# A change to a kernel

A Trainium2 kernel in raw Bass. Each change is traced through the code before it is run; then its result is given, and at the end why.

## The inputs

From the reference program:

~~~python
D_MODEL = 1024
BATCH = 1
SEQ = 256
DEPTH = 2
GRID_W = 64
CTX_LEN = 256
HEAD_DIM = 64
MIX_W = D_MODEL
Q_BLOCK = 128
ROPE_THETA = 10000.0
DIFF_HEADS = MIX_W // 2 // (2 * HEAD_DIM)
DIFF_QK = DIFF_HEADS * 2 * HEAD_DIM
DIFF_V = DIFF_HEADS * 2 * HEAD_DIM
GQA_HEADS = MIX_W // 2 // HEAD_DIM
GQA_KV_HEADS = max(1, GQA_HEADS // 4)
GQA_GROUP = GQA_HEADS // GQA_KV_HEADS
GQA_Q = GQA_HEADS * HEAD_DIM
GQA_KV_W = GQA_KV_HEADS * HEAD_DIM
AB_Q = DIFF_QK + GQA_Q
AB_KV = DIFF_QK + DIFF_V + 2 * GQA_KV_W
AB_OUT = DIFF_V + GQA_Q
WINDOW = 128
WIN_HEADS = MIX_W // 2 // HEAD_DIM
WIN_KV_HEADS = max(1, WIN_HEADS // 4)
WIN_GROUP = WIN_HEADS // WIN_KV_HEADS
WIN_Q = WIN_HEADS * HEAD_DIM
WIN_KV_W = WIN_KV_HEADS * HEAD_DIM
NA_HEADS = MIX_W // 2 // HEAD_DIM
NA_W = NA_HEADS * HEAD_DIM
NA_ROWS_MAX = 8
NA_COLS = 16
CD_Q = WIN_Q + NA_W
CD_KV = 2 * WIN_KV_W + 2 * NA_W
CD_OUT = WIN_Q + NA_W
N_GROUPS = 4
EXPERTS_PER_GROUP = 8
TOP_K_IN_GROUP = 2
MOE_BLOCK = 128
def setup_inputs(seed=0):
    out = dict(first_inputs(seed))
    for name, value in second_inputs(seed + 1).items():
        if name != "x":
            out[name + "_2"] = value
    return out
def setup_inputs(seed=0):
    import zlib
    import numpy as np
    out = dict(_drawn_inputs(seed))
    spreads = {}
    factors = {'mod_b': 5.454,
     'diff_lambda': 7.594,
     'diff_subln_g': 52.28,
     'gqa_qk_g': 63.425,
     'cd_w_out': 4.265,
     'win_sink': 40.815,
     'na_rpb': 51.881,
     'moe_b_group': 64.0,
     'moe_b_router': 54.472,
     'attn_sinks_2': 8.0}
    for name, (base, spread) in spreads.items():
        noise = np.random.default_rng([zlib.crc32(name.encode()), seed]).standard_normal(out[name].shape)
        drawn = base * np.exp(spread * noise) if base else spread * noise
        out[name] = jnp.asarray(drawn.astype(out[name].dtype))
    for name, factor in factors.items():
        out[name] = (out[name] * factor).astype(out[name].dtype)
    return out
~~~

## The kernel

This version passes the check below. Parts that the changes do not touch are left out, as marked.

~~~python
from contextlib import ExitStack
import numpy as np
import concourse.bass as bass
from concourse import mybir
ALU = mybir.AluOpType
ACT = mybir.ActivationFunctionType
AX = mybir.AxisListType
F32 = mybir.dt.float32
I32 = mybir.dt.int32
U32 = mybir.dt.uint32
P = 128
D = 1024
KC = D // P
TS = 256
HD = 64
DEPTH = 2
NE = 32
CAP = 64
FH = 512
RING = 6
NBLK = 48
FFN = 2816
FC = FFN // P
ALPHA = (2.0 * DEPTH) ** 0.25
SCALE = HD ** -0.5
NEG = -1e30
LAM_INIT = 0.2
CONSTS = {}
def build_consts():
    parts, at = [], 0
    def add(name, a):
        nonlocal at
        a = np.asarray(a, np.float32).reshape(P, -1)
        CONSTS[name] = (at, a.shape[1])
        parts.append(a)
        at += a.shape[1]
    p = np.arange(P)
    add("ident", np.eye(P))
    add("ones", np.ones((P, P)))
# ... lines 40 to 44 left out
    add("swap", p[:, None] == other[None, :])
    t = np.arange(TS)
    inv = 10000.0 ** (-np.arange(HD // 4, dtype=np.float32) / np.float32(HD // 4))
    inv = inv.astype(np.float32)
    ang = np.concatenate([(t // 64).astype(np.float32)[:, None] * inv, (t % 64).astype(np.float32)[:, None] * inv], -1)
    cos, sin = np.cos(ang).T, np.sin(ang).T
    add("cos", np.tile(cos, (4, 1)))
    add("sin", np.concatenate([-sin, sin, -sin, sin], 0))
    q = (np.arange(2)[None, :] * P + p[:, None])[:, :, None]
    k = np.arange(TS)[None, None, :]
    add("near", np.where(np.abs(q - k) <= 128, 0.0, NEG))
    col0 = np.clip(q % 64 - 8, 0, 48)
    add("nbhd", np.where((k % 64 >= col0) & (k % 64 < col0 + 16), 0.0, NEG))
    add("swa", np.where((q - k >= 0) & (q - k < 128), k - q, NEG))
    add("causal", np.where(q - k >= 0, k - q, NEG))
    add("iota", np.tile(np.arange(CAP), (P, 1)))
    add("place", np.tile(np.arange(34), (P, 1)))
    add("odd_place", np.tile(np.arange(34) % 2, (P, 1)))
    add("eps_ln", np.full((P, 1), 1e-5))
    add("eps_rms", np.full((P, 1), 1e-6))
    return np.ascontiguousarray(np.concatenate(parts, 1))
CONST_ARRAY = build_consts()
def program(nc, A, out):
    stack = ExitStack()
    with stack:
        def sb(name, shape, dt=F32):
            return stack.enter_context(nc.sbuf_tensor(name, shape, dt))
        sems = {}
        def sem(name):
            if name not in sems:
                sems[name] = stack.enter_context(nc.semaphore(name))
            return sems[name]
        def dram(name, shape, dt=F32):
            return nc.dram_tensor(name, shape, dt, kind="Internal").ap()
        NT = NE + 2
        ring = sb("ring", [P, RING, 4096])
        h = sb("h", [P, 2, KC, TS])
        a = sb("a", [P, 2, KC, TS])
        W = sb("W", [P, 15872])
        cst = sb("cst", [P, CONST_ARRAY.shape[1]])
        cc = sb("cc", [P, KC, 2])
        mods = sb("mods", [P, DEPTH, 6 * KC, 2])
        modb = sb("modb", [P, DEPTH, 6 * KC])
        lng = sb("lng", [P, 4, KC])
        lnb = sb("lnb", [P, 4, KC])
        lng2 = sb("lng2", [P, 4, KC])
        lnb2 = sb("lnb2", [P, 4, KC])
        subg = sb("subg", [P, 1])
        qkg = sb("qkg", [P, 2])
        sinks = sb("sinks", [P, 24])
        convw = sb("convw", [P, DEPTH, 3, 4])
        bgr = sb("bgr", [P, 36])
        neglam = sb("neglam", [P, 4])
        small = sb("small", [P, 64])
        w12 = sb("w12", [P, 2, 4])
        dest_i = sb("dest_i", [P, 2, 4], I32)
        gidx = sb("gidx", [P, 4, 8], U32)
        eidx = sb("eidx", [P, 4, 8], U32)
        sub_i = sb("sub_i", [1, 6, NT], I32)
        np_i = sb("np_i", [1, 1], I32)
        PS = stack.enter_context(nc.psum_tensor("PS", [P, 8, 512], F32))
        Yd = dram("slot_out_dram", [(NBLK + 8) * CAP, D])
        Bd = dram("rpb_dram", [7, 8, 64, 64])
        def C(name):
            o, n = CONSTS[name]
            return cst[:, o:o + n]
        def CR(name, n):
            return C(name).rearrange("p (t k) -> p t k", t=n)
        ident = C("ident")
        def carve(at, *shape):
            n = int(np.prod(shape))
            v = W[:, at:at + n]
            names = "abcd"[:len(shape)]
            if len(shape) > 1:
                v = v.rearrange(f"p ({' '.join(names)}) -> p {' '.join(names)}",
                                **{names[i]: shape[i] for i in range(len(shape) - 1)})
            return v
        tiles = []
        def cols(name, w, n0, n=512):
            tiles.append((name, lambda r, n=n: r[:, 0:KC * n].rearrange("p (c n) -> p c n", c=KC),
                          w[:, n0:n0 + n].rearrange("(c p) n -> p c n", p=P)))
        def rows(name, w, k0, k=512):
            c = k // P
            tiles.append((name, lambda r, c=c: r[:, 0:c * D].rearrange("p (c n) -> p c n", c=c),
                          w[k0:k0 + k, :].rearrange("(c p) n -> p c n", p=P)))
# ... lines 130 to 162 left out
        SEG = [0, seg_start[0], seg_start[1], len(tiles)]
        def slot_of(seq):
            g = 0 if seq < SEG[1] else 1 if seq < SEG[2] else 2
            k = seq - SEG[g]
            return g, seq % RING, k // RING + 1, k
        def loaded(g, slot):
            return sem(f"tile_loaded_{g}_{slot}")
        def moe_loaded(l, slot):
            return sem(f"expert_tile_loaded_{l}_{slot}")
        used = []
        def engine_loop(eng, start, end):
            return nc.Fori(start, end, engines=[eng.engine], hint_back_edge=True)
        class Chain:
            def __init__(self, eng, name):
                self.eng, self.sem, self.n = eng, sem(name), 0
            def __call__(self, ins):
                self.n += 1
                ins.then_inc(self.sem, 1)
                self.eng.wait_ge(self.sem, self.n)
            def mark(self, ins):
                self.n += 1
                ins.then_inc(self.sem, 1)
                return self.n
            def wait(self, n):
                self.eng.wait_ge(self.sem, n)
        stage_count = {}
        def end_stage(eng, name):
            stage_count[name] = stage_count.get(name, 0) + 1
            eng.drain().then_inc(sem("stage_ended"), 1)
            eng.wait_ge(sem("stage_ended"), 4 * stage_count[name])
        MODS_PS = [PS[:, 0, 0:96], PS[:, 7, 0:96]]
        block = stack.enter_context(nc.Block())
        qT = carve(0, 8, 512)
        q1T = carve(0, 8, TS)
        rpbT = carve(2048, 2, 8, TS)
        kT = carve(6144, 6, 512)
        V = carve(9216, 4, 512)
        VS = carve(11264, 4, P)
        TMP = 11776
        sq_b = carve(TMP, 2, 512)
# ... lines 203 to 207 left out
        def proj_list(l):
            L = []
            def feat(tile, m, dst, n, rms=None, rope=False):
                L.append(dict(tile=tile, kind="f", m=m, dst=dst, n=n, rms=rms, rope=rope))
            def toks(tile, c0, n, dst, nt=4):
                for t in range(nt):
                    L.append(dict(tile=tile, kind="t", c0=c0, n=n, tt=t, dst=dst[:, t, 0:n], rms=None, rope=False))
            if l == 0:
                for m in range(4):
                    feat(0, m, qT[:, m, :], 512, None, True)
                for m in range(4):
                    feat(1, m, qT[:, 4 + m, :], 512, 0, True)
# ... lines 220 to 235 left out
        PROJ = [proj_list(0), proj_list(1)]
# ... lines 237 to 254 left out
        def proj2_list():
            L = []
# ... lines 257 to 269 left out
        ATT = TMP
        def att_bufs(at):
            return dict(Sm=carve(at, 2, 512), Pm=carve(at + 1024, 4, 512)[:, :, :], PT=carve(at + 3072, 2, 512))
        def halves(k):
            return slice(HD * k, HD * k + HD)
        def units_of(stage):
            U = []
# ... lines 277 to 333 left out
        UNITS = {s: units_of(s) for s in ("att0", "att1", "att2_0", "att2_1")}
        NO = dict(att0=1, att1=2, att2_0=2, att2_1=2)
        comp_unit = {s: [u for u, x in enumerate(UNITS[s]) for _ in x["comps"]] for s in UNITS}
        def hv(T, c, buf=None):
            b = h if buf is None else buf
            return b[:, :, c, :] if T == 512 else b[:, 0, c, :]
        X = dict(xrow=carve(0, 4, D), xe=carve(4096, KC, CAP), hid=carve(4608, 512), sil=carve(5120, 512),
# ... lines 341 to 343 left out
        R = {}
# ... lines 345 to 353 left out
        def proj_total(L):
            nr, np_ = sum(e["rms"] is not None for e in L), sum(e["rope"] for e in L)
            return dict(mm=len(L), evacuated=len(L), squared=nr, stat=nr, root=nr, normed=nr, rotated=np_, roped=np_)
        def att_total(s):
            u, j = len(UNITS[s]), len(comp_unit[s])
            return dict(scores=j, max=j, exp=j, probs=u, transposed=u, turned=u, pv=u, out=u)
        NORM = dict(mean=1, squared=KC, var=KC, std=1, centred=KC, scaled=KC, normed=KC)
        MIX = dict(NORM, mm=KC, gated=KC, z=KC)
        FAMILIES = {
# ... lines 363 to 373 left out
        def sig(tag, what):
            return sem(f"{family[tag]}_{what}")
        def at(tag, what, v):
            base = 0
            for t, totals in FAMILIES[family[tag]]:
                if t == tag:
                    return sig(tag, what), base + v
                base += totals[what]
        @block.tensor
        def _(pe):
            taken = [0]
            def take(name):
                seq = taken[0]
                assert tiles[seq][0] == name, (tiles[seq][0], name)
                assert len(used) == seq
                g, slot, n, _ = slot_of(seq)
                pe.wait_ge(loaded(g, slot), 16 * n)
                taken[0] += 1
                return tiles[seq][1](ring[:, slot, :])
            def release(s, v):
                used.append((s, v))
            pe.wait_ge(sem("silu_c"), 1)
            def modulation_tile(l, j):
                w = take(f"mod{l}")
                for m in range(4):
                    for c in range(KC):
                        mm = pe.matmul(MODS_PS[l][:, (4 * j + m) * 2:(4 * j + m) * 2 + 2], w[:, c, m * P:m * P + P],
                                       cc[:, c, :], start=(c == 0), stop=(c == KC - 1))
                mm.then_inc(sem("mods_mm"), 1)
                release(sem("mods_mm"), 12 * l + j + 1)
            for j in range(12):
                modulation_tile(0, j)
            end_stage(pe, "pe")
            def project(tag, L, tile_name, x, wide):
                n_rms = n_rope = 0
                w, cur = None, -1
                def stats(g):
                    nonlocal n_rms
                    if g >= 0 and L[g]["rms"] is not None:
                        pe.wait_ge(*at(tag, "squared", n_rms + 1))
                        if n_rms >= 2:
                            pe.wait_ge(*at(tag, "root", n_rms - 1))
                        pe.matmul(PS[:, 4 + n_rms % 2, 0:512], C("mean_h"), sq_b[:, n_rms % 2, :],
                                  start=True, stop=True).then_inc(sig(tag, "stat"), 1)
                        n_rms += 1
                def rotate(g):
                    nonlocal n_rope
                    if g >= 0 and L[g]["rope"]:
                        pe.wait_ge(*at(tag, "evacuated", g + 1))
                        if L[g]["rms"] is not None:
                            pe.wait_ge(*at(tag, "normed", sum(x["rms"] is not None for x in L[:g + 1])))
                        if n_rope >= 2:
                            pe.wait_ge(*at(tag, "roped", n_rope - 1))
                        pe.matmul(PS[:, 6 + n_rope % 2, 0:TS], C("swap"), L[g]["dst"][:, 0:TS],
                                  start=True, stop=True).then_inc(sig(tag, "rotated"), 1)
                        n_rope += 1
                for g, e in enumerate(L):
                    if e["tile"] != cur:
                        w, cur = take(tile_name), e["tile"]
                    if g >= 4:
                        pe.wait_ge(*at(tag, "evacuated", g - 3))
                    for c in range(KC):
                        if e["kind"] == "f":
                            T = e["n"]
                            o = PS[:, g % 4, 0:T]
                            rhs = x[:, :, c, :] if T == 512 else x[:, 0, c, :]
                            if T == 512:
                                o = o.rearrange("p (s t) -> p s t", s=2)
                            mm = pe.matmul(o, w[:, c, e["m"] * P:e["m"] * P + P], rhs,
                                           start=(c == 0), stop=(c == KC - 1))
                        else:
                            tt = e["tt"]
                            mm = pe.matmul(PS[:, g % 4, 0:e["n"]], x[:, tt // 2, c, (tt % 2) * P:(tt % 2) * P + P],
                                           w[:, c, e["c0"]:e["c0"] + e["n"]], start=(c == 0), stop=(c == KC - 1))
                    mm.then_inc(sig(tag, "mm"), 1)
                    if g + 1 == len(L) or L[g + 1]["tile"] != cur:
                        release(*at(tag, "mm", g + 1))
                    stats(g - 1)
                    rotate(g - 2)
                stats(len(L) - 1)
                rotate(len(L) - 2)
                rotate(len(L) - 1)
                end_stage(pe, "pe")
            def attention(stage):
                U, cu = UNITS[stage], comp_unit[stage]
                for i in range(len(U) + 3):
                    if i < len(U):
                        u = U[i]
                        for k, (q, kk) in enumerate(u["comps"]):
                            j = u["j0"] + k
                            if j >= 4:
                                pe.wait_ge(*at(stage, "exp", j - 3))
                            pe.matmul(PS[:, j % 4, 0:u["n"]], q, kk, start=True, stop=True)\
                              .then_inc(sig(stage, "scores"), 1)
                    if 0 <= i - 2 < len(U):
                        v = i - 2
                        u = U[v]
# ... lines 471 to 473 left out
                        for kc in range(u["n"] // P):
                            mm = pe.transpose(PS[:, 4 + v % 2, kc * P:kc * P + P],
                                              UB["Pm"][:, u["j0"] % 4, kc * P:kc * P + P], ident)
                        mm.then_inc(sig(stage, "transposed"), 1)
                    if 0 <= i - 3 < len(U):
                        v = i - 3
                        u = U[v]
                        pe.wait_ge(*at(stage, "turned", v + 1))
                        if v >= NO[stage]:
                            pe.wait_ge(*at(stage, "out", v - NO[stage] + 1))
                        nk = u["n"] // P
                        for kc in range(nk):
                            mm = pe.matmul(PS[u["pb"]:u["pb"] + u["dv"], 6 + v % NO[stage], 0:P], u["v"][kc],
                                           UB["PT"][:, v % 2, kc * P:kc * P + P], start=(kc == 0), stop=(kc == nk - 1))
                        mm.then_inc(sig(stage, "pv"), 1)
                    if stage == "att0" and i % 4 == 3 and i // 4 < 12:
                        modulation_tile(1, i // 4)
                end_stage(pe, "pe")
            UB = att_bufs(ATT)
            def subln():
                for m in range(4):
                    pe.wait_ge(sem("subln_squared"), m + 1)
                    pe.matmul(PS[:, m, :], C("mean_p"), carve(m * 512, 512), start=True, stop=True)\
                      .then_inc(sem("subln_stat"), 1)
                end_stage(pe, "pe")
            def out_proj(tag, tile_name, T, x):
                for g in range(KC):
                    if g % 4 == 0:
                        w = take(tile_name)
                    for c in range(KC):
                        mm = pe.matmul(PS[:, g, 0:T], w[:, c, (g % 4) * P:(g % 4) * P + P], x[:, c, 0:T],
                                       start=(c == 0), stop=(c == KC - 1))
                    mm.then_inc(sig(tag, "mm"), 1)
                    if g % 4 == 3:
                        release(*at(tag, "mm", g + 1))
            def norm(tag, T, per_chunk):
                for c in range(KC):
# ... lines 511 to 522 left out
            def moe(l):
                T = 512 if l == 0 else TS
# ... lines 525 to 551 left out
                def take_tokens():
                    for c in range(KC):
                        for tt in range(nt):
                            mm = pe.matmul(PS[:, 0, c * CAP:c * CAP + CAP], X["xrow"][:, tt, c * P:c * P + P],
                                           X["sel"][:, tt, :], start=(tt == 0), stop=(tt == nt - 1))
                    mm.then_inc(sem(f"x_taken{l}"), 1)
                pe.wait_ge(sem("rows_copied"), 8 if l == 0 else 12)
                pe.wait_ge(sem(f"selected{l}"), 1)
                take_tokens()
                pairs = pe.value_load(np_i[0:1, 0:1], min_val=1, max_val=NE // 2)
                with engine_loop(pe, 0, pairs) as i:
                    for s in range(2):
# ... lines 564 to 569 left out
                        for q in (0, 1):
                            pe.wait_ge(moe_loaded(l, (r0 + 3 * s + q) % RING), loads)
                            pe.sem_inc(sem("pe_step"), 1)
                        with engine_loop(pe, 0, n) as k:
# ... lines 574 to 592 left out
                            pe.sem_inc(sem("pe_step"), 1)
                            pe.wait_ge(moe_loaded(l, (r0 + 3 * s + 2) % RING), loads)
                            pe.sem_inc(sem("pe_step"), 1)
                            for c in range(4):
# ... lines 597 to 623 left out
            for l in range(DEPTH):
# ... lines 625 to 652 left out
                for j in range(6):
                    nm = min(4, FC - 4 * j)
                    for part, nm_ in ((0, f"ffn_gate_{l}"), (1, f"ffn_up_{l}")):
                        w = take(nm_)
                        for m in range(nm):
                            k = 4 * j + m
                            if j and part == 0:
                                pe.wait_ge(*at(tag, "silu", k - 3))
                            if j and part == 1:
                                pe.wait_ge(*at(tag, "hid", k - 3))
                            for c in range(KC):
# ... lines 664 to 666 left out
                            g += 1
                        release(*at(tag, "mm", g))
                end_stage(pe, "pe")
                for j in range(6):
                    nk = min(4, FC - 4 * j)
                    w = take(f"ffn_down_{l}")
                    for c in range(nk):
                        for m in range(KC):
                            mm = pe.matmul(PS[:, m, 0:TS], w[:, c, m * P:m * P + P], hid2[:, 4 * j + c, :],
                                           start=(j == 0 and c == 0), stop=(4 * j + c == FC - 1))
                    mm.then_inc(sem(f"down_{l}"), 1)
                    release(sem(f"down_{l}"), j + 1)
                norm(f"down_{l}", TS, lambda c: KC)
            assert taken[0] == len(tiles)
        @block.scalar
        def _(act):
            link = Chain(act, "act_link")
            loads = [(cst[:, :], A["consts"]), (h[:, 0], A["xT"]), (h[:, 1], A["ctxT"]),
                     (modb[:, :, :], A["mod_bT"]), (lng[:, :, :], A["ln_gT"]), (lnb[:, :, :], A["ln_bT"]),
                     (lng2[:, :, :], A["ln_g2T"]), (lnb2[:, :, :], A["ln_b2T"]), (subg[:, :], A["sublnT"]),
                     (qkg[0:HD, :], A["qkgT"]), (qkg[HD:P, :], A["qkgT"]),
                     (sinks[:, 0:8], A["win_sink"].to_broadcast([P, 8])),
                     (sinks[:, 8:24], A["attn_sinks"].to_broadcast([P, 16])),
                     (convw[:, :, :, :], A["convT"]), (carve(0, 256), A["diff_lambda"].to_broadcast([P, 256]))]
            act.dma_start(small[:, 0:16], A["cT"]).then_inc(sem("c_loaded"), 16)
            for o, i in loads:
                act.dma_start(o, i).then_inc(sem("params"), 16)
            for dr in range(7):
                act.dma_start(Bd[dr], bass.AP(A["na_rpb"].tensor, (dr + 4) * 31 + 15, [[465, 8], [-1, 64], [1, 64]]))\
                   .then_inc(sem("rpb_spread"), 16)
            act.wait_ge(sem("c_loaded"), 16)
            act.activation(cc[:, :, :], small[:, 0:16].rearrange("p (c s) -> p c s", s=2), ACT.Silu)\
               .then_inc(sem("silu_c"), 1)
            act.wait_ge(sem("params"), 16 * len(loads))
            act.wait_ge(sem("lam_dot"), 1)
            act.activation(neglam[:, 1:3], neglam[:, 1:3], ACT.Exp).then_inc(sem("lam_exp"), 1)
            end_stage(act, "act")
            def project(tag, L, dup, rpb=False):
                if rpb:
                    act.wait_ge(sem("rpb_spread"), 16 * 7)
                    for t in range(2):
                        for r in range(2):
                            for kr in range(4):
                                act.dma_start(rpbT[64 * r:64 * r + 64, t, :, 64 * kr:64 * kr + 64],
                                              Bd[kr - (2 * t + r) + 3].rearrange("h q k -> q h k"))\
                                   .then_inc(sem("rpb_loaded"), 16)
                n_rms = 0
                def root(g):
                    nonlocal n_rms
                    if g >= 0 and L[g]["rms"] is not None:
                        act.wait_ge(*at(tag, "stat", n_rms + 1))
                        if n_rms >= 2:
                            act.wait_ge(*at(tag, "normed", n_rms - 1))
                        act.activation(rs_b[:, n_rms % 2, :], PS[:, 4 + n_rms % 2, :], ACT.Sqrt, bias=C("eps_rms"))\
                           .then_inc(sig(tag, "root"), 1)
                        n_rms += 1
                n_sq = 0
                for g, e in enumerate(L):
                    act.wait_ge(*at(tag, "mm", g + 1))
                    act.activation(e["dst"], PS[:, g % 4, 0:e["n"]], ACT.Copy).then_inc(sig(tag, "evacuated"), 1)
                    if e["rms"] is not None:
                        if n_sq >= 2:
                            act.wait_ge(*at(tag, "stat", n_sq - 1))
                        act.wait_ge(*at(tag, "evacuated", g + 1))
                        act.activation(sq_b[:, n_sq % 2, :], e["dst"], ACT.Square).then_inc(sig(tag, "squared"), 1)
                        n_sq += 1
                    root(g - 1)
                root(len(L) - 1)
                kr, kd, n = dup
                nr = sum(e["rope"] for e in L)
                if nr:
                    act.wait_ge(*at(tag, "roped", nr))
                else:
                    act.wait_ge(*at(tag, "evacuated", len(L)))
                for kv in range(2):
                    for i in range(2):
                        act.activation(kd[halves(i), kv, 0:n], kr[halves(kv), 0:n], ACT.Copy)
                end_stage(act, "act")
            def attention(stage):
                U, cu = UNITS[stage], comp_unit[stage]
                B = att_bufs(ATT)
# ... lines 748 to 775 left out
            def subln():
                for m in range(4):
                    act.activation(carve(m * 512, 512), oT[:, m, :], ACT.Square).then_inc(sem("subln_squared"), 1)
                for m in range(4):
                    act.wait_ge(sem("subln_stat"), m + 1)
                    act.activation(carve(2048 + m * 512, 512), PS[:, m, :], ACT.Sqrt, bias=C("eps_rms"))\
                       .then_inc(sem("subln_root"), 1)
                end_stage(act, "act")
            def gated(tag, l, T):
                for g in range(KC):
                    act.wait_ge(*at(tag, "mm", g + 1))
                    if g >= 2:
                        act.wait_ge(*at(tag, "z", g - 1))
                    for s in range(T // TS):
                        ins = act.activation(carve(13824 + (g % 2) * 512 + s * TS, TS), PS[:, g, s * TS:s * TS + TS],
                                             ACT.Copy, scale=mods[:, l, 2 * KC + g, s:s + 1])
                    ins.then_inc(sig(tag, "gated"), 1)
# ... lines 793 to 809 left out
            def moe(l):
                T = 512 if l == 0 else TS
                nt = T // P
                act.dma_start(wgr[:, :, 0:4], A["wgT"][:, l]).then_inc(sem("router_weights"), 16)
                act.dma_start(wgr[:, :, 4:36], A["wrT"][:, l]).then_inc(sem("router_weights"), 16)
                act.dma_start(bgr[:, :], A["bgr"][l:l + 1, :].to_broadcast([P, 36])).then_inc(sem("router_weights"), 16)
                for tt in range(nt):
                    for hf in range(2):
# ... lines 818 to 821 left out
                act.wait_ge(sem("group_max"), l + 1)
                act.activation(R["ge"][:, 0:nt, :], R["ge"][:, 0:nt, :], ACT.Exp).then_inc(sem("group_exp"), 1)
                act.wait_ge(sem("pair_diff"), l + 1)
                act.activation(R["f"][:, 2, 0:nt], R["f"][:, 2, 0:nt], ACT.Exp).then_inc(sem("pair_exp"), 1)
                act.wait_ge(sem("routed"), l + 1)
                def tokens_in():
                    act.activation(X["xe"], PS[:, 0, :].rearrange("p (c t) -> p c t", c=KC), ACT.Copy)\
                       .then_inc(sem(f"x_ready{l}"), 1)
# ... lines 830 to 832 left out
                with engine_loop(act, 0, pairs) as i:
                    for s in range(2):
# ... lines 835 to 837 left out
                        with engine_loop(act, 0, n) as k:
# ... lines 839 to 841 left out
                            act.sem_inc(sem("act_step"), 1)
                            act.activation(X["sil"][CAP:P, :], PS[0:CAP, 2, :], ACT.Silu).then_inc(sem(f"silu{l}"), 1)
                            act.wait_ge(sem(f"x_taken{l}"), j2)
                            act.sem_inc(sem("act_step"), 1)
# ... lines 846 to 874 left out
            for l in range(DEPTH):
# ... lines 876 to 887 left out
                for k in range(FC):
                    j, m = divmod(k, 4)
                    act.wait_ge(*at(tag, "mm", 8 * j + m + 1))
                    if k >= 4:
                        act.wait_ge(*at(tag, "hid", k - 3))
                    act.activation(sg2[:, m, :], PS[:, m, 0:TS], ACT.Silu).then_inc(sig(tag, "silu"), 1)
                end_stage(act, "act")
                norm(f"down_{l}", TS, lng2[:, 2 * l + 1, :], lnb2[:, 2 * l + 1, :])
            act.dma_start(out, h[:, 0]).then_inc(sem("out_stored"), 16)
            act.wait_ge(sem("out_stored"), 16)
        @block.vector
        def _(dve):
            link = Chain(dve, "dve_link")
            dve.wait_ge(sem("params"), 16 * 15)
            lv = carve(0, 4, HD)
            link(dve.tensor_tensor(carve(256, 2, HD), lv[:, 0:4:2, :], lv[:, 1:4:2, :], ALU.mult))
            dve.tensor_reduce(neglam[:, 1:3], carve(256, 2, HD), AX.X, ALU.add).then_inc(sem("lam_dot"), 1)
            dve.wait_ge(sem("lam_exp"), 1)
            link(dve.tensor_tensor(neglam[:, 3:4], neglam[:, 2:3], neglam[:, 1:2], ALU.subtract))
            link(dve.tensor_scalar(neglam[:, 0:1], neglam[:, 3:4], -LAM_INIT, None, ALU.add))
            def take_mods(l):
                dve.wait_ge(sem("mods_mm"), 12 * (l + 1))
                link(dve.tensor_tensor(mods[:, l, :, :], MODS_PS[l].rearrange("p (j s) -> p j s", s=2),
                                       modb[:, l, :].unsqueeze(2).to_broadcast([P, 48, 2]), ALU.add))
                for k in (1, 4):
                    link(dve.tensor_scalar(mods[:, l, k * KC:k * KC + KC, :], mods[:, l, k * KC:k * KC + KC, :],
                                           1.0, None, ALU.add))
            take_mods(0)
            def modulate(l, shift, T, tag=None):
                for c in range(KC):
                    if tag:
                        dve.wait_ge(*at(tag, "normed", c + 1))
                    for s in range(T // TS):
                        dve.tensor_scalar(a[:, s, c, :], h[:, s, c, :], mods[:, l, (shift + 1) * KC + c, s:s + 1],
                                          mods[:, l, shift * KC + c, s:s + 1], ALU.mult, ALU.add)
            modulate(0, 0, 512)
            end_stage(dve, "dve")
            def project(tag, L):
                n_rms = n_rope = 0
                for g, e in enumerate(L):
                    if e["rms"] is not None:
                        dve.wait_ge(*at(tag, "root", n_rms + 1))
                        link(dve.reciprocal(rs_b[:, n_rms % 2, :], rs_b[:, n_rms % 2, :]))
                        dve.scalar_tensor_tensor(out=e["dst"], in0=e["dst"], scalar=qkg[:, e["rms"]:e["rms"] + 1],
                                                 in1=rs_b[:, n_rms % 2, :], op0=ALU.mult, op1=ALU.mult)\
                           .then_inc(sig(tag, "normed"), 1)
                        n_rms += 1
                    if e["rope"]:
                        d = e["dst"][:, 0:TS]
                        b = rp_b[:, n_rope % 2, :]
                        dve.wait_ge(*at(tag, "rotated", n_rope + 1))
                        dve.tensor_tensor(b, PS[:, 6 + n_rope % 2, 0:TS], C("sin"), ALU.mult)
                        link(dve.tensor_tensor(d, d, C("cos"), ALU.mult))
                        dve.tensor_tensor(d, d, b, ALU.add).then_inc(sig(tag, "roped"), 1)
                        n_rope += 1
            def attention(stage):
                U = UNITS[stage]
                B = att_bufs(ATT)
                S8 = lambda base, j: small[:, base + j % 8:base + j % 8 + 1]
                for i in range(len(U) + 1):
                    if i < len(U):
                        u = U[i]
                        n = u["n"]
                        for j in range(u["j0"], u["j1"]):
                            dve.wait_ge(*at(stage, "scores", j + 1))
                            src = PS[:, j % 4, 0:n]
                            if u["mask"]:
                                if j >= 2:
                                    dve.wait_ge(*at(stage, "exp", j - 1))
                                mk, mn, mul = u["mask"]
# ... lines 958 to 963 left out
                    if i >= 1:
                        pu = U[i - 1]
                        for j in range(pu["j0"], pu["j1"]):
                            dve.wait_ge(*at(stage, "exp", j + 1))
                            if pu["sink"] is not None:
                                link(dve.tensor_tensor(S8(16, j), S8(16, j), S8(24, j), ALU.add))
                            got_sum = link.mark(dve.reciprocal(S8(32, j), S8(16, j)))
                    if i < len(U):
                        link.wait(got_max)
                        for j in range(u["j0"], u["j1"]):
                            if u["sink"] is not None:
                                link(dve.tensor_scalar(S8(0, j), S8(0, j), SCALE, u["sink"], ALU.mult, ALU.max))
                                dve.tensor_scalar(S8(8, j), S8(0, j), -1.0, None, ALU.mult).then_inc(sig(stage, "max"), 1)
                            else:
                                dve.tensor_scalar(S8(8, j), S8(0, j), -SCALE, None, ALU.mult).then_inc(sig(stage, "max"), 1)
                    if i >= 1:
                        link.wait(got_sum)
                        n, j = pu["n"], pu["j0"]
                        p = B["Pm"][:, j % 4, 0:n]
                        if not pu["diff"]:
                            dve.tensor_scalar(p, p, S8(32, j), None, ALU.mult).then_inc(sig(stage, "probs"), 1)
                        else:
                            scaled = link.mark(dve.tensor_scalar(S8(40, j + 1), S8(32, j + 1), neglam[:, 0:1], None, ALU.mult))
                            done = link.mark(dve.tensor_scalar(p, p, S8(32, j), None, ALU.mult))
                            link.wait(done)
                            dve.scalar_tensor_tensor(out=p, in0=B["Pm"][:, (j + 1) % 4, 0:n], scalar=S8(40, j + 1), in1=p,
                                                     op0=ALU.mult, op1=ALU.add).then_inc(sig(stage, "probs"), 1)
                if stage == "att0":
                    take_mods(1)
                end_stage(dve, "dve")
            def subln():
                for m in range(4):
                    dve.wait_ge(sem("subln_root"), m + 1)
                    r = carve(2048 + m * 512, 512)
                    link(dve.reciprocal(r, r))
                    link(dve.scalar_tensor_tensor(out=oT[:, m, :], in0=oT[:, m, :], scalar=subg[:, 0:1], in1=r,
                                                  op0=ALU.mult, op1=ALU.mult))
                    dve.tensor_scalar(oT[:, m, :], oT[:, m, :], 1.0 - LAM_INIT, None, ALU.mult)
                end_stage(dve, "dve")
            def residual(tag, T, gated):
                for g in range(KC):
                    if gated:
                        dve.wait_ge(*at(tag, "gated", g + 1))
                        o = carve(13824 + (g % 2) * 512, T)
                    else:
                        dve.wait_ge(*at(tag, "mm", g + 1))
                        o = PS[:, g, 0:T]
                    if T == 512:
                        o = o.rearrange("p (s t) -> p s t", s=2)
                    dve.scalar_tensor_tensor(out=hv(T, g), in0=hv(T, g), scalar=ALPHA, in1=o, op0=ALU.mult, op1=ALU.add)\
                       .then_inc(sig(tag, "z"), 1)
# ... lines 1015 to 1028 left out
            def moe(l):
                T = 512 if l == 0 else TS
# ... lines 1031 to 1078 left out
                def running(src):
                    link(dve.memset(R["cum"][:, 0:16], 0.0))
                    link(dve.memset(R["cum2"][:, 0:16], 0.0))
                    link(dve.tensor_copy(R["cum"][:, 16:48], src))
                    x, y = R["cum"], R["cum2"]
                    for sh in (1, 2, 4, 8, 16):
                        link(dve.tensor_tensor(y[:, 16:48], x[:, 16:48], x[:, 16 - sh:48 - sh], ALU.add))
                        x, y = y, x
                    return x[:, 16:48]
# ... lines 1088 to 1094 left out
                def over_places(x):
                    return x.unsqueeze(1).to_broadcast([P, NT, NE])
# ... lines 1097 to 1147 left out
                def place_first(k, tt):
                    return dve.tensor_scalar(X["sel"][:, tt, :], C("iota"), R["dd"][:, 0, tt:tt + 1], None, ALU.is_equal)
                def place_second(tt):
                    return dve.scalar_tensor_tensor(out=X["sel"][:, tt, :], in0=C("iota"), scalar=R["dd"][:, 1, tt:tt + 1],
                                                    in1=X["sel"][:, tt, :], op0=ALU.is_equal, op1=ALU.add)
# ... lines 1153 to 1274 left out
        def _(pool):
            link = Chain(pool, "pool_link")
            def idle(n):
                for _ in range(n):
                    end_stage(pool, "pool")
            def moe(l):
                T = 512 if l == 0 else TS
                nt = T // P
                for s in range(2):
                    pool.sem_inc(sem(f"y_stored{l}_{s}"), 32)
                pool.sem_inc(sem(f"y_copied{l}"), 1)
                pool.sem_inc(sem(f"w13_done{l}"), 1)
                pool.sem_inc(sem(f"w2_done{l}"), 1)
                end_stage(pool, "pool")
                pool.wait_ge(sem("y_all"), l + 1)
                for tt in range(nt):
                    b = tt % 2
                    if tt >= 2:
                        pool.wait_ge(sem(f"moe{l}_back"), 2 * (tt - 1))
                    for k, y in enumerate((X["y1"], X["y2"])):
                        pool.indirect_dma_start(out=y[:, b, :], out_offset=None, in_=Yd[0:NBLK * CAP, :],
                                                in_offset=bass.IndirectOffsetOnAxis(ap=dest_i[:, k, tt:tt + 1], axis=0))\
                            .then_inc(sem(f"y_gathered{l}_{b}"), 16)
                end_stage(pool, "pool")
            idle(4)
            pool.memset(carve(0, 2 * D), 0.0).then_inc(sem("zero_rows"), 1)
            pool.wait_ge(sem("zero_rows"), 1)
            for b in range(NBLK * CAP // 256):
                pool.dma_start(Yd[b * 256:b * 256 + 256, :].rearrange("(p r) n -> p (r n)", p=P), carve(0, 2 * D))\
                    .then_inc(sem("blocks_zeroed"), 16)
            pool.wait_ge(sem("blocks_zeroed"), 16 * (NBLK * CAP // 256))
            idle(1)
            moe(0)
            idle(3)
            moe(1)
            idle(2 * 6)
        @block.sync
        def _(sp):
            def load(seq):
                g, slot, n, k = slot_of(seq)
                name, view, src = tiles[seq]
                sp.dma_start(view(ring[:, slot, :]), src).then_inc(loaded(g, slot), 16)
            def expert(l, s, e, r0):
                for k, w in enumerate(("moe_w1", "moe_w3", "moe_w2")):
                    c = 4 if k == 2 else KC
                    if isinstance(e, int):
                        src = A[w][l, e].rearrange("(c p) n -> p c n", c=c)
                    else:
                        src = A[w][l, bass.ds(e, 1)].rearrange("a (c p) n -> p (a c) n", c=c)
                    yield k, ring[:, (r0 + 3 * s + k) % RING, :].rearrange("p (c n) -> p c n", c=c), src
            sp.wait_ge(sem("c_loaded"), 16)
            for g in range(3):
                for seq in range(SEG[g], SEG[g + 1]):
                    k = seq - SEG[g]
                    if g == 0 and k >= RING:
                        sp.wait_ge(*used[seq - RING])
                    elif g > 0 and k < RING:
                        l = g - 1
                        if k in (0, 3):
                            done = sp.value_load(sub_i[0:1, 4, k // 3:k // 3 + 1], min_val=1, max_val=NBLK + 1)
                        what = "w2_done" if k % 3 == 2 else "w13_done"
                        sp.wait_ge(sem(f"{what}{l}"), done)
                    elif g > 0:
                        sp.wait_ge(*used[seq - RING])
                    load(seq)
                if g < 2:
                    l, r0 = g, SEG[g + 1] % RING
                    for seq in range(SEG[g + 1] - RING, SEG[g + 1]):
                        sp.wait_ge(*used[seq])
                    sp.wait_ge(sem("routed"), l + 1)
                    pairs = sp.value_load(np_i[0:1, 0:1], min_val=1, max_val=NE // 2)
                    with engine_loop(sp, 0, pairs) as i:
                        for s in range(2):
                            e = sp.value_load(sub_i[0:1, 2, bass.ds(i * 2 + s, 1)], min_val=0, max_val=NE - 1)
                            done = sp.value_load(sub_i[0:1, 3, bass.ds(i * 2 + s, 1)], min_val=1, max_val=NBLK)
                            for k, dst, src in expert(l, s, e, r0):
                                what = "w2_done" if k == 2 else "w13_done"
                                sp.wait_ge(sem(f"{what}{l}"), done)
                                sp.dma_start(dst, src).then_inc(moe_loaded(l, (r0 + 3 * s + k) % RING), 16)
def kernel(**inputs):
    import concourse.bacc as _bacc
    from concourse.bass_utils import run_bass_kernel_spmd as _run
    def get(n):
        return np.asarray(inputs[n])
    def chunks(v):
        v = v.reshape(v.shape[:-1] + (-1, P))
        return np.moveaxis(v, -1, 0)
# ... lines 1362 to 1385 left out
    for name, v in arrays.items():
        v = np.ascontiguousarray(v)
        maps[f"in_{name}"] = v
        aps[name] = nc.dram_tensor(f"in_{name}", v.shape, mybir.dt.from_np(v.dtype), kind="ExternalInput").ap()
    out = nc.dram_tensor("out_dram", (P, KC, TS), F32, kind="ExternalOutput").ap()
# ... lines 1391 to 1394 left out
~~~

## The check

Each version is built for the chip and then run in the instruction-level simulator with its race detector on. The run must end, and the outputs must be finite and agree with the reference within bounds. A version can fail by a data race, a semaphore race, a deadlock, NaN or inf, wrong values, a read of memory that it has not written, or a refusal by the build. The simulator fills memory that was never written with NaN and refuses most reads of bytes that still belong to an earlier tile. The race detector takes semaphore waits and drains, with what follows from them, as order. Queue order serves between TensorE's matmuls and transposes, except in the row-tile case below; on another engine it does not order a compute instruction's write after an earlier compute instruction's read, whatever the distance. It also counts as data races, when nothing orders them, two engines on one PSUM bank and 32-partition quadrant, reads included; two matmuls from different row tiles of one tiling mode into one bank and quadrant; and two Pool instructions in which different Q7 cores both read or both write the same 16 partitions, the cores being counted from each operand's start partition. A wait on an engine's compute instruction covers its earlier compute instructions. Most reads of SBUF or PSUM bytes last written under another tensor's name are refused, padding included.

## Change 1, to the kernel above

~~~diff
--- before.py
+++ after.py
@@ -58,6 +58,7 @@
     add("swa", np.where((q - k >= 0) & (q - k < 128), k - q, NEG))
     add("causal", np.where(q - k >= 0, k - q, NEG))
     add("iota", np.tile(np.arange(CAP), (P, 1)))
+    add("pick_side", (p[:, None] % 32 == np.arange(2)[None, :]))
     add("place", np.tile(np.arange(34), (P, 1)))
     add("odd_place", np.tile(np.arange(34) % 2, (P, 1)))
     add("eps_ln", np.full((P, 1), 1e-5))
@@ -82,7 +83,6 @@
         a = sb("a", [P, 2, KC, TS])
         W = sb("W", [P, 15872])
         cst = sb("cst", [P, CONST_ARRAY.shape[1]])
-        cc = sb("cc", [P, KC, 2])
         mods = sb("mods", [P, DEPTH, 6 * KC, 2])
         modb = sb("modb", [P, DEPTH, 6 * KC])
         lng = sb("lng", [P, 4, KC])
@@ -190,7 +190,10 @@
             stage_count[name] = stage_count.get(name, 0) + 1
             eng.drain().then_inc(sem("stage_ended"), 1)
             eng.wait_ge(sem("stage_ended"), 4 * stage_count[name])
-        MODS_PS = [PS[:, 0, 0:96], PS[:, 7, 0:96]]
+        mrow = carve(4096, 2, 512)
+        cc = carve(5120, KC, 32)
+        MODS_PS = [PS[:, 0, 0:96], PS[:, 6, 256:352]]
+        ROW_PS = [[PS[:, 2, :], PS[:, 3, :]], [PS[:, 7, :], PS[:, 7, :]]]
         block = stack.enter_context(nc.Block())
         qT = carve(0, 8, 512)
         q1T = carve(0, 8, TS)
@@ -392,17 +395,31 @@
                 return tiles[seq][1](ring[:, slot, :])
             def release(s, v):
                 used.append((s, v))
+            pe.wait_ge(sem("cc_cleared"), 1)
             pe.wait_ge(sem("silu_c"), 1)
-            def modulation_tile(l, j):
+            def modulation_rows(l, j):
                 w = take(f"mod{l}")
+                back = 2 if l == 0 else 1
+                if j >= back:
+                    pe.wait_ge(sem("mod_row_copied"), 12 * l + j - back + 1)
+                for c in range(KC):
+                    g = 32 * (c % 4)
+                    mm = pe.matmul(ROW_PS[l][j % 2][g:g + 32, :], cc[:, c, :], w[:, c, :], start=(c < 4), stop=(c >= 4),
+                                   skip_group_check=True)
+                mm.then_inc(sem("mod_rows"), 1)
+                release(sem("mod_rows"), 12 * l + j + 1)
+            def modulation_turn(l, j):
+                pe.wait_ge(sem("mod_row_copied"), 12 * l + j + 1)
                 for m in range(4):
-                    for c in range(KC):
-                        mm = pe.matmul(MODS_PS[l][:, (4 * j + m) * 2:(4 * j + m) * 2 + 2], w[:, c, m * P:m * P + P],
-                                       cc[:, c, :], start=(c == 0), stop=(c == KC - 1))
+                    mm = pe.matmul(MODS_PS[l][:, (4 * j + m) * 2:(4 * j + m) * 2 + 2], mrow[:, j % 2, m * P:m * P + P],
+                                   C("pick_side"), start=True, stop=True)
                 mm.then_inc(sem("mods_mm"), 1)
-                release(sem("mods_mm"), 12 * l + j + 1)
+            pe.wait_ge(sem("consts_loaded"), 16)
             for j in range(12):
-                modulation_tile(0, j)
+                modulation_rows(0, j)
+                if j:
+                    modulation_turn(0, j - 1)
+            modulation_turn(0, 11)
             end_stage(pe, "pe")
             def project(tag, L, tile_name, x, wide):
                 n_rms = n_rope = 0
@@ -487,7 +504,9 @@
                                            UB["PT"][:, v % 2, kc * P:kc * P + P], start=(kc == 0), stop=(kc == nk - 1))
                         mm.then_inc(sig(stage, "pv"), 1)
                     if stage == "att0" and i % 4 == 3 and i // 4 < 12:
-                        modulation_tile(1, i // 4)
+                        modulation_rows(1, i // 4)
+                    if stage == "att0" and i % 4 == 1 and 0 < i // 4 < 13:
+                        modulation_turn(1, i // 4 - 1)
                 end_stage(pe, "pe")
             UB = att_bufs(ATT)
             def subln():
@@ -681,7 +700,7 @@
         @block.scalar
         def _(act):
             link = Chain(act, "act_link")
-            loads = [(cst[:, :], A["consts"]), (h[:, 0], A["xT"]), (h[:, 1], A["ctxT"]),
+            loads = [(h[:, 0], A["xT"]), (h[:, 1], A["ctxT"]),
                      (modb[:, :, :], A["mod_bT"]), (lng[:, :, :], A["ln_gT"]), (lnb[:, :, :], A["ln_bT"]),
                      (lng2[:, :, :], A["ln_g2T"]), (lnb2[:, :, :], A["ln_b2T"]), (subg[:, :], A["sublnT"]),
                      (qkg[0:HD, :], A["qkgT"]), (qkg[HD:P, :], A["qkgT"]),
@@ -689,18 +708,21 @@
                      (sinks[:, 8:24], A["attn_sinks"].to_broadcast([P, 16])),
                      (convw[:, :, :, :], A["convT"]), (carve(0, 256), A["diff_lambda"].to_broadcast([P, 256]))]
             act.dma_start(small[:, 0:16], A["cT"]).then_inc(sem("c_loaded"), 16)
+            act.dma_start(cst[:, :], A["consts"]).then_inc(sem("consts_loaded"), 16)
+            act.wait_ge(sem("c_loaded"), 16)
+            act.wait_ge(sem("cc_cleared"), 1)
+            act.activation(cc[:, :, 0:2], small[:, 0:16].rearrange("p (c s) -> p c s", s=2), ACT.Silu)\
+               .then_inc(sem("silu_c"), 1)
             for o, i in loads:
                 act.dma_start(o, i).then_inc(sem("params"), 16)
+            act.wait_ge(sem("params"), 16 * len(loads))
+            act.wait_ge(sem("consts_loaded"), 16)
+            act.wait_ge(sem("lam_dot"), 1)
+            act.activation(neglam[:, 1:3], neglam[:, 1:3], ACT.Exp).then_inc(sem("lam_exp"), 1)
+            end_stage(act, "act")
             for dr in range(7):
                 act.dma_start(Bd[dr], bass.AP(A["na_rpb"].tensor, (dr + 4) * 31 + 15, [[465, 8], [-1, 64], [1, 64]]))\
                    .then_inc(sem("rpb_spread"), 16)
-            act.wait_ge(sem("c_loaded"), 16)
-            act.activation(cc[:, :, :], small[:, 0:16].rearrange("p (c s) -> p c s", s=2), ACT.Silu)\
-               .then_inc(sem("silu_c"), 1)
-            act.wait_ge(sem("params"), 16 * len(loads))
-            act.wait_ge(sem("lam_dot"), 1)
-            act.activation(neglam[:, 1:3], neglam[:, 1:3], ACT.Exp).then_inc(sem("lam_exp"), 1)
-            end_stage(act, "act")
             def project(tag, L, dup, rpb=False):
                 if rpb:
                     act.wait_ge(sem("rpb_spread"), 16 * 7)
@@ -898,7 +920,9 @@
         @block.vector
         def _(dve):
             link = Chain(dve, "dve_link")
-            dve.wait_ge(sem("params"), 16 * 15)
+            dve.memset(cc[:, :, :], 0.0).then_inc(sem("cc_cleared"), 1)
+            dve.wait_ge(sem("consts_loaded"), 16)
+            dve.wait_ge(sem("params"), 16 * 14)
             lv = carve(0, 4, HD)
             link(dve.tensor_tensor(carve(256, 2, HD), lv[:, 0:4:2, :], lv[:, 1:4:2, :], ALU.mult))
             dve.tensor_reduce(neglam[:, 1:3], carve(256, 2, HD), AX.X, ALU.add).then_inc(sem("lam_dot"), 1)
@@ -912,6 +936,13 @@
                 for k in (1, 4):
                     link(dve.tensor_scalar(mods[:, l, k * KC:k * KC + KC, :], mods[:, l, k * KC:k * KC + KC, :],
                                            1.0, None, ALU.add))
+            def copy_mod_row(l, j):
+                dve.wait_ge(sem("mod_rows"), 12 * l + j + 1)
+                if j >= 2:
+                    dve.wait_ge(sem("mods_mm"), 12 * l + j - 1)
+                dve.tensor_copy(mrow[:, j % 2, :], ROW_PS[l][j % 2]).then_inc(sem("mod_row_copied"), 1)
+            for j in range(12):
+                copy_mod_row(0, j)
             take_mods(0)
             def modulate(l, shift, T, tag=None):
                 for c in range(KC):
@@ -945,6 +976,8 @@
                 B = att_bufs(ATT)
                 S8 = lambda base, j: small[:, base + j % 8:base + j % 8 + 1]
                 for i in range(len(U) + 1):
+                    if stage == "att0" and i % 4 == 0 and 0 < i // 4 < 13:
+                        copy_mod_row(1, i // 4 - 1)
                     if i < len(U):
                         u = U[i]
                         n = u["n"]
~~~

### Trace

1. Hunks in order.
- `build_consts`: adds "pick_side", [128, 2]; later offsets in `cst` shift by 2.
- The tensor `cc` [P, KC, 2] goes; `mrow = carve(4096, 2, 512)` (W 4096..5119) and `cc = carve(5120, KC, 32)` (W 5120..5375) arrive. `MODS_PS[1]` moves from bank 7 to bank 6 columns 256:352. `ROW_PS` uses banks 2 and 3 for layer 0, bank 7 twice for layer 1.
- PE: `modulation_tile` splits into `modulation_rows` and `modulation_turn`; semaphores cc_cleared, mod_row_copied, mod_rows, consts_loaded.
- PE att0: rows at i%4==3, turns at i%4==1.
- ACT: consts leave `loads` for their own semaphore; Silu moves forward; the `Bd` DMAs move after the stage end.
- DVE: clears `cc`, waits params 16*14, adds `copy_mod_row` in both layers.

2. Is the mathematics kept? `cc[:, c, :]` is a stationary [128, 32], `w[:, c, :]` a moving [128, 512], the output 32 partitions at g = 0, 32, 64, 96 for c = 0..3, then the same four for c = 4..7. `start=(c < 4)` opens each quadrant once and c = 4..7 adds. The Trainium skill's PSUM page makes the zero region bank × quadrant, so the start at g = 32 leaves quadrant 0 alone. Row 32q + s then holds side s over chunks q and q+4. The turn sums over all 128 partitions with `p % 32 == s`, giving the full sum over eight chunks, 128 outputs by 2. Rows 2..31 are products with the zeros of the memset, so they are finite. The value is right.

3. Who writes `cc` before its read? DVE `memset(cc)` increments cc_cleared; ACT waits for it before writing `cc[:, :, 0:2]`, and PE waits cc_cleared and silu_c. pick_side is covered on PE by `pe.wait_ge(sem("consts_loaded"), 16)`. The name is W throughout. Closed.

4. Does the count 16*14 fit? Remaining loads: two for h, modb, lng, lnb, lng2, lnb2, subg, two for qkg, two for sinks, convw, diff_lambda: 14. The ACT wait uses `len(loads)`, equal. ACT's Exp waits lam_dot, which DVE gives after params; DVE then waits lam_exp and goes on to the copies. No cycle.

5. Layer 0 pipeline. j=0: rows into bank 2, mod_rows 1. j=1: rows into bank 3, then turn(0) waits mod_row_copied 1. j=2: rows wait mod_row_copied 1, so bank 2 has been read. DVE copy j=2 waits mods_mm 1, turn 0, before it overwrites mrow[0]. j=11: rows wait 10, copy waits mods_mm 10; turn(11) waits 12. `take_mods(0)` waits mods_mm 12. Turns write bank 0 while DVE reads banks 2 and 3, so no bank is shared without a wait. Holds.

6. Layer 1 counts. PE rows(1, 0) is issued at i=3 into bank 7; rows(1, j) waits mod_row_copied 12 + j, so the single bank was read before reuse. DVE copy(1, 0) is at i=4 and waits mod_rows 13; PE i=3 needs the probabilities and exps of earlier units, which DVE has issued or waited for by the end of its i=3. PE turn(1, 0) at i=5 waits mod_row_copied 13, given at the start of DVE i=4. A middle trip, j=5: rows at i=23, copy at DVE 24 (waits mods_mm 16, turn(1, 3) at i=17), turn at i=25. The last, j=11: rows at i=47, copy at DVE i=48, turn at i=49. That needs 48 units or so; the list in `units_of` is partly left out, but rows at i=47 were already reached in the passing code, and 12 heads by 4 query tiles gives 48, with `range(len(U) + 3)` reaching 50. No deadlock is seen.

7. Does W 4096..5375 hold anything else while used? `qT` ends at 4096, `kT` begins at 6144, `rpbT` (2048..6143) serves layer 1's projection after att0. Lines 203 to 207 are left out, and any buffer there is not decided here.

8. Does moving `MODS_PS[1]` to bank 6 meet the attention's own use? `NO = dict(att0=1, ...)`, so att0's PV output is `PS[u["pb"]:u["pb"] + u["dv"], 6 + v % NO[stage], 0:P]` with v % 1 = 0: bank 6, every unit. Before the change bank 7 was outside this. The turn writes `PS[:, 6, 256:352]`, all 128 partitions, with `start=True`. The first question is accumulation: the turn clears the bits of bank 6 over all quadrants. It is placed after the complete kc loop of PV unit v, and the next group begins with `start=(kc == 0)`. Data stays, so no sum is lost. This half closes.

9. The second question is who else touches bank 6 at that time. At i=5 PE issues PV for v=2, whose last matmul increments "pv", and then, without another instruction, `modulation_turn(1, 0)`. Its only wait is `pe.wait_ge(sem("mod_row_copied"), 13)`. The evacuation of unit 2 out of bank 6 is released by that "pv"; its reader is in the left-out part of ACT's attention, but PE's own `pe.wait_ge(*at(stage, "out", v - NO[stage] + 1))` before the next PV shows that "out" marks the bank as read, and TensorE cannot read PSUM. The reader is thus another engine.

10. Does mod_row_copied imply out(2)? The copy is at the beginning of DVE's i=4, after DVE's i=3 work, waiting on mod_rows given at PE i=3. It precedes PV of unit 2 and follows nothing from it. The wait on "out" that PE took in i=5 was for v=2: out ≥ 2, units 0 and 1 only. The wait for out ≥ 3 comes at i=6, after the turn. Nothing orders the read of unit 2 against the four matmuls of the turn.

11. Do different columns save it? Output columns 0:128 and 256:352 are disjoint, but the skill's PSUM page counts a TensorE write and another engine's read in one bank × quadrant as a collision whatever the columns. The PV rows, 64 or 128 of them from `pb`, lie within the turn's 128 partitions. The check counts this as a data race. It recurs at i=9, 13, up to 49.

12. Remaining place: `take_mods(1)` waits mods_mm 24 and reads bank 6, while PE after the turn at i=49 still has PV at i=50 for bank 6, with no wait between; a second case of the same conflict. The `Bd` DMAs after the stage end are covered by the rpb_spread wait in `project`.

13. Weighing: layer 0's modulation stage comes first and is ordered throughout. In att0 the first turn, at i=5, writes bank 6 while the evacuation of the unit just multiplied is unordered with it, on every schedule. The forecast is a refusal by the race detector for a PSUM bank conflict in att0.

Verdict before the run: it fails with a data race (chance of passing: 5 in 100).

### Result

The version failed with a data race.

~~~text
PsumBankConflict: PSUM bank conflict (core 0): Activation READ(PS) and the earlier PE WRITE(PS) both use PSUM bank 6, partitions 0-31, and nothing orders them: the earlier instruction is PE instruction #380 and engine Activation is only synchronized with PE instructions through #376.
Prior Instruction I-550 :  PE Matmult out=[dt.float32@PS_set+3334:[[4096, 128], [1, 2]]] in=[dt.float32@cst_set+3520:[[3592, 128], [1, 2]], dt.float32@W_set+4480:[[15872, 128], [1, 128]]] start_tensor_calc=True stop_tensor_calc=True tile_size=(128, 128) tile_position=(0, 0)  update:S[mods_mm]++1
Current Instruction I-6280 : ACT Activation wait:S[attention_pv]>=3 out=[dt.float32@a_set+1024:[[4096, 128], [1, 128]]] in=[dt.float32@PS_set+3072:[[4096, 128], [1, 128]], 0, 1, 0] func=ActivationFunctionType.Copy  update:S[attention_out]++1
~~~

## Trying a fix

Steps 9 to 11 found it: PE #377 to #380 are `modulation_turn(1, 0)`, columns 256 to 263 of bank 6, issued after #376, the PV end behind `attention_pv>=3`. The turn belongs behind PE's existing "out" wait, before PV; step 12's `take_mods(1)` needs every "out".

~~~diff
--- before.py
+++ after.py
@@ -499,4 +499,6 @@
                         if v >= NO[stage]:
                             pe.wait_ge(*at(stage, "out", v - NO[stage] + 1))
+                        if stage == "att0" and i % 4 == 1 and 0 < i // 4 < 13:
+                            modulation_turn(1, i // 4 - 1)
                         nk = u["n"] // P
                         for kc in range(nk):
@@ -506,6 +508,4 @@
                     if stage == "att0" and i % 4 == 3 and i // 4 < 12:
                         modulation_rows(1, i // 4)
-                    if stage == "att0" and i % 4 == 1 and 0 < i // 4 < 13:
-                        modulation_turn(1, i // 4 - 1)
                 end_stage(pe, "pe")
             UB = att_bufs(ATT)
@@ -1023,4 +1023,5 @@
                                                      op0=ALU.mult, op1=ALU.add).then_inc(sig(stage, "probs"), 1)
                 if stage == "att0":
+                    dve.wait_ge(*at(stage, "out", len(U)))
                     take_mods(1)
                 end_stage(dve, "dve")
~~~

At i=5 the turn follows out ≥ 2, and the next evacuation waits for pv 3, issued after it, so bank 6 is ordered on both sides. PV's start still opens its group. DVE's last wait orders PV and ACT before `take_mods(1)`. The turn at i=49 runs if there are 47 units or more; 48 are likely. A left-out buffer over W 4096 to 5375 is the remaining risk; passing is likely. Chance of passing: 85 in 100.

The patched version passed the check.

The run confirms that the patched version passes, so there are at least 48 units and no left-out buffer in W spoils the checked values; it was not run on a chip. The patch cures the fault by order. On every fourth trip from i=5 to i=49 PV now queues behind the turn's wait, and `take_mods(1)` behind the last evacuation. No run tested that wait alone. The forecast's 47 units suffice for PE only; the copy at DVE i=48 needs 48.

## Why change 1 failed

The deciding rule comes from the check and the Trainium skill's PSUM page: two engines on one bank and quadrant need an order between them, whatever columns they touch. Before the change `PS[:, 7, 0:96]` kept modulation out of the bank that `att0` uses for every PV product. On a chip an overlap raises PSUM_COLLISION and can return wrong data to the reader; how often this kernel would meet it was not measured.

The trace in hindsight. Steps 8 to 10 decided it, and they hold: the bank is shared, and the turn waits on nothing that follows the evacuation of v=2. The message confirms that unit and the first turn.

Step 6's 48 units and step 11's PV row count rested on left-out lines. The message shows the ACT read of unit 2 spanning 128 partitions, the 64-row units stay unprinted, and the pass of the patched version bears out the units. Step 7's lines 203 to 207 stay unprinted; that pass shows no harm from them. Step 12's second conflict was never reached by the failing run; the patched version orders it with a wait on "out".

To carry over. When a PSUM target moves to another bank, list every access to that bank in the quadrants it covers, and check that waits order each new write and read, one way or the other, against the reads and writes of every other engine. A wait for the data that an instruction consumes need not do this, and disjoint columns do not help.
